# A change to a kernel

A Trainium2 kernel in raw Bass. Each change is traced through the code before it is run; then its result is given, and at the end why.

## The inputs

From the reference program:

~~~python
D_MODEL = 1024
BATCH = 1
SEQ = 512
DEPTH = 2
F32 = jnp.float32
N_BRANCH = 4
ROPE_THETA = 500000.0
NORM_EPS = 1e-6
Q_BLOCK = 128
NEG_INF = -1e30
GDN_HEADS = 4
GDN_DK = 64
GDN_DV = 64
GDN_CONV = 4
GDN_CHUNK = 64
MLA_HEADS = 4
MLA_Q_LORA = 256
MLA_KV_LORA = 128
MLA_NOPE = 64
MLA_ROPE = 32
MLA_DV = 64
RWKV_HEADS = 4
RWKV_DH = 64
RWKV_DECAY_LORA = 64
RWKV_AAA_LORA = 64
RWKV_GATE_LORA = 128
RWKV_GN_EPS = 64e-5
DSA_HEADS = 4
DSA_DH = 64
IDX_HEADS = 8
IDX_DH = 64
IDX_TOPK_MAX = 256
D_FF = 4 * D_MODEL
GDN_QKV = 2 * GDN_HEADS * GDN_DK + GDN_HEADS * GDN_DV
GDN_SPLITS = (GDN_QKV, GDN_HEADS, GDN_HEADS, GDN_HEADS * GDN_DV)
MLA_SPLITS = (MLA_Q_LORA, MLA_KV_LORA, MLA_ROPE)
RWKV_W = RWKV_HEADS * RWKV_DH
RWKV_SPLITS = (RWKV_W, RWKV_W, RWKV_W, RWKV_DECAY_LORA, RWKV_AAA_LORA, RWKV_GATE_LORA)
DSA_W = DSA_HEADS * DSA_DH
DSA_SPLITS = (IDX_HEADS * IDX_DH, IDX_DH, IDX_HEADS, DSA_W, DSA_W, DSA_W)
GATE_SPLITS = (D_MODEL,) * N_BRANCH
~~~

The reference program's inputs, by name, type and shape:

~~~text
x: float32 [1, 512, 1024]
positions: int32 [1, 512]
mix_norm_g: float32 [2, 1024]
w_in: float32 [2, 1024, 7920]
gdn_conv_w: float32 [2, 4, 768]
gdn_a_log: float32 [2, 4]
gdn_dt_bias: float32 [2, 4]
gdn_norm_g: float32 [2, 64]
mla_q_norm_g: float32 [2, 256]
mla_kv_norm_g: float32 [2, 128]
mla_w_uq: float32 [2, 256, 384]
mla_w_ukv: float32 [2, 128, 512]
rwkv_mu: float32 [2, 1024]
rwkv_w0: float32 [2, 256]
rwkv_w_w2: float32 [2, 64, 256]
rwkv_a0: float32 [2, 256]
rwkv_w_a2: float32 [2, 64, 256]
rwkv_w_g2: float32 [2, 128, 256]
rwkv_k_k: float32 [2, 256]
rwkv_k_a: float32 [2, 256]
rwkv_r_k: float32 [2, 4, 64]
rwkv_ln_w: float32 [2, 256]
rwkv_ln_b: float32 [2, 256]
w_out_gdn: float32 [2, 256, 1024]
w_out_mla: float32 [2, 256, 1024]
w_out_rwkv: float32 [2, 256, 1024]
w_out_dsa: float32 [2, 256, 1024]
w_o: float32 [2, 1024, 1024]
mlp_norm_g: float32 [2, 1024]
w_up: float32 [2, 1024, 4096]
w_down: float32 [2, 4096, 1024]
final_norm_g: float32 [1024]
~~~

## The kernel

This version passes the check below. Parts that the changes do not touch are left out, as marked.

~~~python
from contextlib import ExitStack
import numpy as np
import concourse.bass as bass
from concourse import mybir
ALU = mybir.AluOpType
ACT = mybir.ActivationFunctionType
F32 = mybir.dt.float32
F32R = mybir.dt.float32r
I32 = mybir.dt.int32
AX_X = mybir.AxisListType.X
P = 128
T = 512
# ... lines 13 to 15 left out
TT = T // P
C = 64
# ... lines 18 to 34 left out
OUT_RING = 6
SPLIT = 2
# ... lines 37 to 54 left out
UNITS = unit_list()
NU = len(UNITS)
# ... lines 57 to 105 left out
    at, cols = 0, []
# ... lines 107 to 122 left out
def build(nc, x_in, pos_in, wstream, par_in, const_in, tabs, x_dram, out):
    ctx = ExitStack()
    with ctx:
        def sb(name, shape, dt=F32):
            return ctx.enter_context(nc.sbuf_tensor(name, shape, dt))
        def sem(name):
            return ctx.enter_context(nc.semaphore(name))
        h_hi = sb("h_hi", [P, KT, T], F32R)
# ... lines 131 to 142 stand in the diff
        un_z = sb("un_z", [P, 2, 4 * C])
        pc = sb("pc", [P, 2, NC])
        ab = sb("ab", [P, TT, 16])
        gsm = sb("gsm", [P, 6, M])
        m8 = sb("m8", [P, 8])
        sml = sb("sml", [P, 16])
        att = sb("att", [P, 3, 4])
        AQ = 45
        with nc.sbuf_tensor("arena", [P, AQ * T], F32) as arena:
            pass
        parts = sb("parts", [P, 4, KT, T], F32R)
        def ar(q, shape, at=0):
            n = int(np.prod(shape))
            v = arena[:, q * T + at:q * T + at + n]
            if len(shape) == 1:
                return v
            names = " ".join("abcd"[:len(shape)])
            return v.rearrange(f"p ({names}) -> p {names}", **{k: s for k, s in zip("abcd", shape)})
        xT = ar(AQ - KT, (KT, T))
        def cst(name):
            a, w = CONST[name]
            return consts[:, a:a + w]
# ... lines 165 to 170 left out
        S, per, before, key = {}, {}, {}, {}
# ... lines 172 to 184 left out
        out_here = [sem(f"out_here{i}") for i in range(OUT_RING)]
# ... lines 186 to 199 left out
        for name, n in (
# ... lines 201 to 213 left out
            ("g_sq2", 1), ("g_gv", 2), ("g_gr", 1), ("g_gs", 1), ("g_out", 1),
            ("misc_in", 2), ("ab_in", 1),
            ("d_in", 8), ("d_vf", 2), ("d_v", 2), ("d_ik", 2), ("d_rot", 8), ("d_sc", 24), ("d_acc", 24), ("d_bias", 4),
            ("d_ss", 16), ("d_p", 16), ("d_pn", 16), ("d_pt", 16), ("d_o", 16), ("d_kz", 2),
            ("m_in", 2), ("m_sq", 1), ("m_nv", 2), ("m_rec", 1), ("m_rs", 1), ("m_c", 1), ("m_q", 4), ("m_k", 4), ("m_v", 2),
# ... lines 219 to 224 stand in the diff
        def at(l, name, k):
            return l * per[key[name]] + before[name] + k
# ... lines 227 to 253 left out
        def merges_to(g):
            return sum(UNITS[i % NU][0] == "merge" for i in range(g))
        block = ctx.enter_context(nc.Block())
        R = dict(
            rw=ar(0, (4, T + 1)), rm=ar(9, (8, T)), sw=ar(5, (2, T)), cs=ar(7, (2, T)), a=ar(35, (2, T)), g=ar(29, (2, T)),
            p=ar(17, (2, T)), pi=ar(19, (2, T)), pe=ar(21, (2, T)), kk=ar(23, (2, T)), tmp=ar(25, (2, T)),
            rt=ar(27, (2, T)), et=ar(0, (2, T)), bd=ar(31, (2, T)), kd=ar(33, (2, T)),
            bh=ar(39, (2, T)), kh=ar(41, (2, T)), bon=ar(43, (2, T)),
            e_tok=ar(17, (TT, 256)), b_tok=ar(19, (TT, 256)), k_tok=ar(21, (TT, 256)), v_tokz=ar(23, (TT, 2, 256)),
# ... lines 263 to 266 left out
        G = dict(
# ... lines 268 to 271 left out
            e_tok=ar(15, (TT, 256)), v_tok=ar(19, (TT, 256)), b_tok=ar(17, (TT, 256)),
            x=ar(25, (M, C)), y=ar(27, (M, C)), t=ar(29, (M, C)),
            wt=ar(0, (2, T)), up=ar(4, (TT, 256)), o=ar(7, (2, T)), sq2=ar(9, (2, T)),
            g_wide=ar(41, (M * C,)), b_wide=ar(43, (M * C,)),
        )
        conv_out = lambda c: mg[:, (c + 6) % 8, :]
# ... lines 278 to 288 stand in the diff
        xout = ar(0, (TT, D))
# ... lines 290 to 292 left out
        relu = ar(32, (2, T))
        relu2 = ar(34, (2, T))
# ... lines 295 to 302 left out
        def _(sp):
# ... lines 304 to 309 left out
            for g in range(L * NU):
# ... lines 311 to 314 left out
                if UNITS[u][0] == "merge":
                    n = merges_to(g)
                    if n >= OUT_RING:
                        sp.wait_ge(S["mg_done"], n - OUT_RING + 1)
                    sp.dma_start(out_ring[:, n % OUT_RING, :, :], wstream[g, :, KT * P:].rearrange("p (k n) -> p k n", n=P)).then_inc(out_here[n % OUT_RING], 16)
# ... lines 320 to 329 left out
            for half in range(2):
                cols = slice(half * D // 2, (half + 1) * D // 2)
                sp.wait_ge(S["o_tok"], TT * (half + 1))
# ... lines 333 to 335 left out
        def _(pool):
            pool.dma_start(par[:], par_in[0]).then_inc(par_here, 16)
            for g in range(L * NU):
                l, u = divmod(g, NU)
                pool.wait_ge(S["split_hi"], g + 1)
                for half in range(2):
                    ks = slice(4 * half, 4 * half + 4)
# ... lines 343 to 354 stand in the diff
                if UNITS[u] == ("merge", 3, 2):
                    pool.wait_ge(S["d_o"], at(l, "d_o", 16))
                    pool.dma_start(Mv["tab"], tabs[1].rearrange("k p t -> p k t")).then_inc(tab_m_here, 16)
                if UNITS[u] == ("up", 2) and l + 1 < L:
# ... lines 359 to 361 left out
        def _(pe):
            mm = nc.tensor.matmul
# ... lines 364 to 371 left out
            def split_product(g, b, hi, lo, sem_name=None, k0=0):
# ... lines 373 to 382 left out
            def feat_group(want, l, hi, lo, pool, done, sem_name=None, k0=0):
# ... lines 384 to 386 left out
                split_product(g, b, hi, lo, sem_name, k0).then_inc(a_full if pool == "a" else v_full, 1)
            def mean_square(l):
# ... lines 389 to 391 left out
                mm(b[:], cst("ones"), sums[1], start=True, stop=True).then_inc(v_full, 1)
# ... lines 393 to 405 left out
            def gates(l, br, i):
                numbers = []
                for j in range(2):
                    g = begin_unit(("merge", br, 2 * i + j), l)
                    numbers.append(merges_to(g))
                    b, reader, emptied = banks.next("a", "mg_sig")
# ... lines 412 to 430 stand in the diff
                    g = begin_unit(("merge", br, 2 * i + j), l)
                    numbers.append(merges_to(g))
# ... lines 433 to 515 left out
            def scan(l, x, V, fill):
                pe.wait_ge(S[x + "_s0"], at(l, x + "_s0", 1))
                pe.wait_ge(S[x + "_wt"], at(l, x + "_wt", 2))
                for c in range(NC):
                    t, par_ = divmod(c, 2)
                    rows = slice(par_ * C, (par_ + 1) * C)
# ... lines 522 to 556 left out
            def attention(l, x, q_of, k_of, v, fill):
                steps = [(qt, h) for qt in range(TT) for h in range(H)]
                for i in range(len(steps) + 3):
                    if i < len(steps):
                        qt, h = steps[i]
                        b, reader, emptied = banks.next("v", x + "_ss")
                        pe.wait_ge(reader, emptied)
                        mm(b[:, 0:(qt + 1) * P], q_of(h, qt), k_of(h, (qt + 1) * P), start=True, stop=True).then_inc(v_full, 1)
                    if 2 <= i < len(steps) + 2:
                        j = i - 2
                        qt, h = steps[j]
                        b, reader, emptied = banks.next("a", x + "_pt")
                        pe.wait_ge(reader, emptied)
                        pe.wait_ge(S[x + "_pn"], at(l, x + "_pn", j + 1))
                        for k in range(qt + 1):
                            ins = nc.tensor.transpose(b[:, k * P:(k + 1) * P], V_ss(x)[:, j % 4, k * P:(k + 1) * P], cst("ident"))
                        ins.then_inc(a_full, 1)
                    if i >= 3:
                        j = i - 3
                        qt, h = steps[j]
                        b, reader, emptied = banks.next("v", x + "_o")
                        pe.wait_ge(reader, emptied)
                        pe.wait_ge(S[x + "_pt"], at(l, x + "_pt", j + 1))
                        rows = slice((h % 2) * C, (h % 2 + 1) * C)
                        for k in range(qt + 1):
                            ins = mm(b[rows, 0:P], v[:, k, h * C:(h + 1) * C], V_pt(x)[:, j % 2, k, :],
                                     start=k == 0, stop=k == qt)
                        ins.then_inc(v_full, 1)
                    fill(i)
# ... lines 586 to 597 left out
            for l in range(L):
# ... lines 599 to 609 left out
                def low_rank(weights, act_tile):
                    for f in range(2):
                        b, reader, emptied = banks.next("a", "r_lora")
                        pe.wait_ge(reader, emptied)
                        mm(b[:], weights[:, f * P:(f + 1) * P], act_tile, start=True, stop=True).then_inc(a_full, 1)
# ... lines 615 to 651 left out
                block_sums(l, "r_sq2", 1, R["sq"], 2, "r_gv")
# ... lines 653 to 661 stand in the diff
                        b, reader, emptied = banks.next("a", "g_feat")
                        pe.wait_ge(reader, emptied)
                        for t in range(TT):
                            m = t * H + 2 * f
                            wide = G["g_wide" if src == "g" else "b_wide"][:, m * C:(m + 2) * C]
                            ins = mm(b[:, t * P:(t + 1) * P], wide, cst(rhs), start=True, stop=True)
                        ins.then_inc(a_full, 1)
                b, reader, emptied = banks.next("v", "g_gc")
                pe.wait_ge(reader, emptied)
# ... lines 671 to 678 stand in the diff
                pair_matrices(G["co"][:, 2:4, :], G["co"][:, 0:2, :], "g")
# ... lines 680 to 689 left out
                for i in range(10):
# ... lines 691 to 696 left out
                    if i == 1:
                        for nm in ("dup", "dup_rot"):
                            b, reader, emptied = banks.next("v", "d_ik")
                            pe.wait_ge(reader, emptied)
                            mm(b[:], cst(nm), misc[:, 1, :], start=True, stop=True).then_inc(v_full, 1)
                    if 2 <= i:
                        j = i - 2
                        src = Dv["iq"][:, j, :] if j < 4 else Dv["q"][:, j - 4, :] if j < 6 else Dv["k"][:, j - 6, :]
                        b, reader, emptied = banks.next("v", "d_rot")
                        pe.wait_ge(reader, emptied)
# ... lines 707 to 712 stand in the diff
                    for t2 in range(2):
                        for f in range(2):
                            t = 2 * half + t2
                            ins = nc.tensor.transpose(b[:, t2 * 256 + f * P:t2 * 256 + (f + 1) * P], Dv["vf"][:, f, t * P:(t + 1) * P], cst("ident"))
                    ins.then_inc(a_full, 1)
# ... lines 718 to 728 stand in the diff
                pe.wait_ge(S["d_kz"], at(l, "d_kz", 2))
# ... lines 730 to 738 stand in the diff
                for k in range(2):
                    ins = mm(b[:], cst("ones"), Mv["sq"][:, k, :], start=k == 0, stop=k == 1)
                ins.then_inc(v_full, 1)
# ... lines 742 to 748 stand in the diff
                    pe.wait_ge(reader, emptied)
                    for k in range(2):
                        ins = mm(b[0:96, :], pr("uq")[:, k * 384 + h * 96:k * 384 + (h + 1) * 96], Mv["cq"][:, k, :], start=k == 0, stop=k == 1)
                    ins.then_inc(a_full, 1)
                for h in range(H):
                    b, reader, emptied = banks.next("a", "m_k")
                    pe.wait_ge(reader, emptied)
                    mm(b[0:64, :], pr("ukv")[:, h * P:h * P + C], misc[:, 0, :], start=True, stop=True).then_inc(a_full, 1)
# ... lines 757 to 766 left out
                mm(b[0:96, :], cst("rot_m")[64:96, 0:96], misc[64:96, 1, :], start=True, stop=True).then_inc(v_full, 1)
                for h in range(H):
                    b, reader, emptied = banks.next("v", "m_rot")
# ... lines 770 to 776 stand in the diff
                pe.wait_ge(S["m_v"], at(l, "m_v", 2))
                numbers = []
                pieces = gate_pieces(l, 1, 0, numbers)
# ... lines 780 to 790 stand in the diff
                    else:
                        feat_group(("wo", i), l, mg_hi, mg_lo, "v", "wo_done")
                for q in range(QUARTERS + 1):
# ... lines 794 to 800 left out
                    if q >= 1:
                        for i in range(8):
                            hi, lo = up_hi[(q - 1) % 2], up_lo[(q - 1) % 2]
# ... lines 804 to 818 left out
        def _(act):
# ... lines 820 to 824 left out
            def invert(l, x, V, fill):
                for half in range(2):
                    act.wait_ge(a_full, filled.next())
                    b = filled.bank()
                    act_fn(V["t"][:, half * M // 2:(half + 1) * M // 2, :], bank_m(b), ACT.Copy).then_inc(S[x + "_ti"], 1)
                for n in range(len(LEVELS)):
                    fill(n)
            def tok(l, x, V, names):
                for nm in names:
                    for half in range(2):
                        act.wait_ge(a_full, filled.next())
                        b = filled.bank()
                        if nm == "v_tokz":
                            for p in range(2):
                                rows = slice(p * C, (p + 1) * C)
# ... lines 840 to 844 left out
            def after_inverse(l, x, V):
                for p_ in range(2):
# ... lines 847 to 849 left out
                    act_fn(wt[:, :, p_, :], bank_m(b), ACT.Copy).then_inc(S[x + "_wt"], 1)
                for half in range(2):
                    act.wait_ge(a_full, filled.next())
                    b = filled.bank()
                    act_fn(V["up"][:, 2 * half:2 * half + 2, :], b[:].rearrange("p (t n) -> p t n", n=256), ACT.Copy).then_inc(S[x + "_u"], 1)
            def outputs(l, x, V, fill):
                for c in range(NC):
                    act.wait_ge(a_full, filled.next())
                    b = filled.bank()
# ... lines 859 to 864 stand in the diff
                    b = filled.bank()
                    n = sigs[0]
                    if n >= 2:
                        act.wait_ge(S["mg_done"], n - 1)
# ... lines 869 to 874 stand in the diff
                    n = sigs[0] + (i == GATE_STEPS[11])
                    if n >= 2:
# ... lines 877 to 882 stand in the diff
                    n = sigs[0]
# ... lines 884 to 886 left out
            def split_next():
                g = units[0]
                if g < L * NU:
                    act.wait_ge(w_here[g % RING], 16 * (g // RING + 1))
                    act_fn(w_hi[:, g % SPLIT, :, :], ring[:, g % RING, :, :],
                           ACT.Copy).then_inc(S["split_hi"], 1)
# ... lines 893 to 897 left out
            def norm_root(l, parts=True):
                act.wait_ge(S["n_rec"], at(l, "n_rec", 1))
                act_fn(root, root, ACT.Sqrt).then_inc(S["n_rs"], 1)
                if parts:
                    for k in range(KT):
                        act.wait_ge(S["n_g"], at(l, "n_g", k + 1))
                        act_fn(h_hi[:, k, :], mg[:, k, :], ACT.Copy).then_inc(S["n_hi"], 1)
            def attention(l, x, V, fill):
                steps = [(qt, h) for qt in range(TT) for h in range(H)]
                for i in range(len(steps) + 3):
                    if i < len(steps):
                        qt, h = steps[i]
                        n = (qt + 1) * P
                        act.wait_ge(S[x + "_ss"], at(l, x + "_ss", i + 1))
                        act_fn(V["ss"][:, i % 4, 0:n], V["ss"][:, i % 4, 0:n], ACT.Exp, bias=att[:, 0, i % 4:i % 4 + 1], accum_out=att[:, 1, i % 4:i % 4 + 1]).then_inc(S[x + "_p"], 1)
                    if 2 <= i < len(steps) + 2:
                        j = i - 2
                        qt, h = steps[j]
                        act.wait_ge(a_full, filled.next())
                        b = filled.bank()
                        if j >= 2:
                            act.wait_ge(S[x + "_o"], at(l, x + "_o", j - 1))
                        act_fn(V["pt"][:, j % 2, 0:qt + 1, :], b[:, 0:(qt + 1) * P].rearrange("p (k n) -> p k n", n=P), ACT.Copy).then_inc(S[x + "_pt"], 1)
                    fill(i)
            split_next()
            split_next()
            for l in range(L):
# ... lines 925 to 963 left out
                act_fn(R["tmp"], R["tmp"], ACT.Sqrt).then_inc(S["r_l2s"], 1)
                take_rw(6)
                act.wait_ge(S["r_cum"], at(l, "r_cum", 1))
                act_fn(R["p"], R["cs"], ACT.Exp, scale=-DECAY).then_inc(S["r_dec"], 1)
                act_fn(R["pi"], R["cs"], ACT.Exp, scale=DECAY).then_inc(S["r_dec"], 1)
                act.wait_ge(S["r_ex"], at(l, "r_ex", 1))
                act_fn(R["pe"], R["sw"], ACT.Exp, scale=-DECAY).then_inc(S["r_dec"], 1)
                take_rw(7)
                for i in range(2):
                    act.wait_ge(a_full, filled.next())
                    b = filled.bank()
                    act_fn(misc[:, i, :], b[:], ACT.Copy).then_inc(S["misc_in"], 1)
# ... lines 976 to 978 left out
                act_fn(ab[:, :, :], b[:].rearrange("p (t n) -> p t n", n=P)[:, :, 96:112], ACT.Copy).then_inc(S["ab_in"], 1)
                for i in range(6):
                    act.wait_ge(a_full, filled.next())
                    b = filled.bank()
                    act_fn(G["ci"][:, i, :], b[:], ACT.Copy).then_inc(S["g_in"], 1)
# ... lines 984 to 993 left out
                for i in range(2):
                    act.wait_ge(a_full, filled.next())
                    b = filled.bank()
                    act_fn(G["zi"][:, i, :], b[:], ACT.Copy).then_inc(S["g_z"], 1)
# ... lines 998 to 1001 left out
# ... lines 1002 to 1007 stand in the diff
                act_fn(sml[:, 8:12], pr("a_log"), ACT.Exp).then_inc(S["g_t2"], 1)
                act.wait_ge(act_step, l + 1)
                act_fn(gsm[:, 1, :], gsm[:, 1, :], ACT.Ln, bias=1.0).then_inc(S["g_sp"], 1)
                for i in range(6):
# ... lines 1012 to 1015 left out
                    act_fn(dst, b[:], ACT.Exp if i < 4 else ACT.Copy).then_inc(S["g_feat"], 1)
# ... lines 1017 to 1029 left out
                def rectify(qt):
                    n = (qt + 1) * P
                    for h in range(8):
# ... lines 1033 to 1035 left out
                        if i >= 2:
                            act.wait_ge(S["d_acc"], at(l, "d_acc", i - 1))
# ... lines 1038 to 1043 stand in the diff
                        act_fn(G["sq2"], G["sq2"], ACT.Sqrt).then_inc(S["g_gs"], 1)
                    act.wait_ge(a_full, filled.next())
                    b = filled.bank()
                    dst = Dv["iq"][:, i, :] if i < 4 else Dv["q"][:, i - 4, :] if i < 6 else Dv["k"][:, i - 6, :]
                    act_fn(dst, b[:], ACT.Copy).then_inc(S["d_in"], 1)
                    split_next()
                for f in range(2):
                    act.wait_ge(a_full, filled.next())
                    b = filled.bank()
                    act_fn(Dv["vf"][:, f, :], b[:], ACT.Copy).then_inc(S["d_vf"], 1)
                    split_next()
                for half in range(2):
                    act.wait_ge(a_full, filled.next())
                    b = filled.bank()
                    act_fn(Dv["v"][:, 2 * half:2 * half + 2, :], b[:].rearrange("p (t n) -> p t n", n=256), ACT.Copy).then_inc(S["d_v"], 1)
                for qt in range(1, TT):
# ... lines 1060 to 1062 left out
                    if qt == 2:
                        for j in range(2):
                            act.wait_ge(a_full, filled.next())
                            b = filled.bank()
                            act_fn(Mv["cq"][:, j, :], b[:], ACT.Copy).then_inc(S["m_in"], 1)
# ... lines 1068 to 1073 stand in the diff
                act_fn(Mv["rs"], Mv["rs"], ACT.Sqrt).then_inc(S["m_rs"], 1)
                merge_sig(l)
                for h in range(H):
                    act.wait_ge(a_full, filled.next())
                    b = filled.bank()
                    act_fn(Mv["q"][0:96, h, :], b[0:96, :], ACT.Copy).then_inc(S["m_q"], 1)
                for h in range(H):
                    act.wait_ge(a_full, filled.next())
                    b = filled.bank()
                    act_fn(Mv["k"][0:64, h, :], b[0:64, :], ACT.Copy).then_inc(S["m_k"], 1)
                for half in range(2):
                    act.wait_ge(a_full, filled.next())
                    b = filled.bank()
# ... lines 1087 to 1092 stand in the diff
                    if i:
                        merge_sig(l)
                    for m in range(mg_tile, mg_tile + 2):
                        act.wait_ge(S["mg_done"], at(l, "mg_done", 24 + m + 1))
                        act_fn(mg_hi[:, m, :], mg[:, m, :], ACT.Copy).then_inc(S["mg_hi"], 1)
                    mg_tile += 2
                act.wait_ge(x_back, 16 * (l + 1))
                for m in range(8):
                    act.wait_ge(S["wo_done"], at(l, "wo_done", m + 1))
                    act_fn(h_hi[:, m, :], xT[:, m, :], ACT.Copy, scale=pr("mlp_g", m)).then_inc(S["n_hi"], 1)
# ... lines 1103 to 1123 left out
            for half in range(2):
                for t in range(TT):
                    act.wait_ge(a_full, filled.next())
                    b = filled.bank()
                    act_fn(xout[:, t, half * T:(half + 1) * T], b[:], ACT.Copy).then_inc(S["o_tok"], 1)
        @block.vector
        def _(dve):
# ... lines 1131 to 1146 left out
            MUL, ADD, SUB = ALU.mult, ALU.add, ALU.subtract
# ... lines 1148 to 1189 left out
            def invert(l, x, V, fill):
# ... lines 1191 to 1195 left out
                for n, s in enumerate(LEVELS):
# ... lines 1197 to 1205 left out
                    for ms in halves:
                        dve.wait_ge(v_full, filled.next())
                        b = filled.bank()
                        v.tensor_tensor(V["x"][:, ms, :], V["x"][:, ms, :], bank3(b, C), SUB).then_inc(S[x + "_x"], 1)
                    fill(n)
            def scan(l, x, V, fill):
# ... lines 1212 to 1214 left out
                for c in range(NC):
                    t, par_ = divmod(c, 2)
                    rows = slice(par_ * C, (par_ + 1) * C)
                    dve.wait_ge(v_full, filled.next())
                    b = filled.bank()
                    v.tensor_tensor(un_z[rows, par_, :], V["up"][rows, t, :], b[rows, 0:4 * C], SUB).then_inc(S[x + "_ws"], 1)
# ... lines 1221 to 1232 left out
            def merge(l, first=False):
                for _ in range(2):
                    n = merged[0]
                    m = n % 8
                    dve.wait_ge(v_full, filled.next())
                    b = filled.bank()
                    dve.wait_ge(S["mg_sig"], n + 1)
                    s = sg[:, n % 2, :]
                    if first:
                        v.tensor_tensor(mg[:, m, :], b[:], s, MUL).then_inc(S["mg_done"], 1)
                        dve.wait_ge(S["mg_done"], reached("mg_done"))
                    else:
                        tt(s, b[:], s, MUL)
# ... lines 1246 to 1252 stand in the diff
                        qt, h = steps[i]
                        n = (qt + 1) * P
                        dve.wait_ge(v_full, filled.next())
                        b = filled.bank()
                        if i >= 4:
                            dve.wait_ge(S[x + "_pt"], at(l, x + "_pt", i - 3))
                        ss = V["ss"][:, i % 4, 0:n]
                        stt(ss, b[:, 0:n], scale, bias(qt), MUL, ADD)
                        v.tensor_reduce(att[:, 0, i % 4:i % 4 + 1], ss, AX_X, ALU.max, negate=True).then_inc(S[x + "_ss"], 1)
                        reached(x + "_ss")
                    if 1 <= i <= len(steps):
                        j = i - 1
                        qt, h = steps[j]
                        n = (qt + 1) * P
                        dve.wait_ge(S[x + "_p"], at(l, x + "_p", j + 1))
                        link(v.reciprocal(att[:, 2, j % 4:j % 4 + 1], att[:, 1, j % 4:j % 4 + 1]))
                        ss = V["ss"][:, j % 4, 0:n]
                        v.tensor_scalar(ss, ss, att[:, 2, j % 4:j % 4 + 1], None, MUL).then_inc(S[x + "_pn"], 1)
                        reached(x + "_pn")
                    if i >= 3:
                        qt, h = steps[i - 3]
# ... lines 1274 to 1280 stand in the diff
            link(v.memset(misc[:], 0.0))
# ... lines 1282 to 1290 left out
            for l in range(L):
                dve.wait_ge(par_here, 16 * (l + 1))
                norm(l, "mix_g")
                if l == 0:
# ... lines 1295 to 1307 left out
                    for i in range(2):
# ... lines 1309 to 1311 left out
                        v.tensor_scalar(cos, cos, -2.0, 1.0, MUL, ADD).then_inc(S["tab"], 1)
                        dve.wait_ge(S["tab"], reached("tab"))
# ... lines 1314 to 1329 left out
                v.tensor_tensor(R["tmp"], R["kk"], R["kk"], MUL).then_inc(S["r_sq"], 1)
# ... lines 1331 to 1344 left out
                    v.tensor_scalar(R["tmp"][:, f, :], b[:], EPS, None, ADD).then_inc(S["r_l2"], 1)
# ... lines 1346 to 1357 left out
                    v.scalar_tensor_tensor(R["tmp"][:, f, :], k_[:, f, :], pr("r_k", f), r_[:, f, :], MUL, MUL).then_inc(S["r_bsq"], 1)
# ... lines 1359 to 1425 left out
                tt(R["o"], R["o"], R["sq"], MUL)
# ... lines 1427 to 1434 stand in the diff
                dve.wait_ge(S["ab_in"], at(l, "ab_in", 1))
                th = lambda i: gsm[:, i, :].rearrange("p (t h) -> p t h", h=H)
                tt(th(0), ab[:, :, 0:4], pr("dt").unsqueeze(1).to_broadcast([P, TT, H]), ADD)
# ... lines 1438 to 1490 left out
                v.reciprocal(G["sq2"], G["sq2"]).then_inc(S["g_gr"], 1)
# ... lines 1492 to 1498 stand in the diff
                link(v.memset(Dv["ikz"], 0.0))
                dve.wait_ge(v_full, filled.next())
                b = filled.bank()
                for hp in range(2):
                    hr = slice(hp * C, (hp + 1) * C)
                    ins = v.tensor_tensor(Dv["ikz"][hr, hp, :], b[hr, :], cos[hr, :], MUL)
# ... lines 1505 to 1508 left out
                v.tensor_tensor(Dv["tmp"], b[:], sin, MUL).then_inc(S["d_ik"], 1)
# ... lines 1510 to 1513 left out
                def select(qt):
# ... lines 1515 to 1528 left out
                    src = sc
                    for r in range(TOPK // 8):
                        link(v.max(m8[:], src))
                        if r < TOPK // 8 - 1:
                            link(v.match_replace(wk, m8[:], src, -3e38))
                            src = wk
# ... lines 1535 to 1541 left out
                    v.tensor_scalar(Dv["bias"][:, qt, 0:n], gt, -NEG, NEG, MUL, ADD).then_inc(S["d_bias"], 1)
                    dve.wait_ge(S["d_bias"], reached("d_bias"))
                for i in range(8):
                    if i == 4:
                        select(1)
                    x_ = Dv["iq"][:, i, :] if i < 4 else Dv["q"][:, i - 4, :] if i < 6 else Dv["k"][:, i - 6, :]
                    dve.wait_ge(v_full, filled.next())
                    b = filled.bank()
                    tt(Dv["tmp"], b[:], sin, MUL)
                    tt(x_, x_, cos, MUL)
                    v.tensor_tensor(x_, x_, Dv["tmp"], ADD).then_inc(S["d_rot"], 1)
                    dve.wait_ge(S["d_rot"], reached("d_rot"))
# ... lines 1554 to 1565 stand in the diff
                link(v.memset(Mv["bias"], 0.0))
                v.tensor_copy(Mv["bias"][:, 3 * P:T], cst("causal")).then_inc(S["m_bias"], 1)
                dve.wait_ge(S["m_bias"], reached("m_bias"))
                dve.wait_ge(S["m_in"], at(l, "m_in", 2))
                tt(Mv["sq"][:, 0:2, :], Mv["cq"], Mv["cq"], MUL)
                v.tensor_tensor(Mv["sq"][:, 2, :], misc[:, 0, :], misc[:, 0, :], MUL).then_inc(S["m_sq"], 1)
# ... lines 1572 to 1576 left out
                v.tensor_scalar(Mv["rs"][:, 0, :], b[:], 1.0 / 256, EPS, MUL, ADD).then_inc(S["m_nv"], 1)
# ... lines 1578 to 1580 left out
                v.tensor_scalar(Mv["rs"][:, 1, :], b[:], 1.0 / 128, EPS, MUL, ADD).then_inc(S["m_nv"], 1)
                dve.wait_ge(S["m_nv"], reached("m_nv"))
                v.reciprocal(Mv["rs"], Mv["rs"]).then_inc(S["m_rec"], 1)
# ... lines 1584 to 1587 left out
                v.scalar_tensor_tensor(misc[:, 0, :], misc[:, 0, :], pr("kv_g", 0), Mv["rs"][:, 1, :], MUL, MUL).then_inc(S["m_c"], 1)
# ... lines 1589 to 1592 left out
                v.tensor_tensor(Mv["tmp"][rp, :], b[rp, :], sin, MUL).then_inc(S["m_krb"], 1)
                dve.wait_ge(S["m_krb"], reached("m_krb"))
                tt(Mv["kr"][rp, :], misc[rp, 1, :], cos, MUL)
                for h in range(H):
                    v.tensor_tensor(Mv["k"][rp, h, :], Mv["kr"][rp, :], Mv["tmp"][rp, :], ADD).then_inc(S["m_kr"], 1)
                    dve.wait_ge(S["m_kr"], reached("m_kr"))
                for h in range(H):
                    dve.wait_ge(v_full, filled.next())
                    b = filled.bank()
                    tt(Mv["tmp"][rp, :], b[rp, :], sin, MUL)
                    x_ = Mv["q"][rp, h, :]
                    tt(x_, x_, cos, MUL)
# ... lines 1605 to 1611 stand in the diff
                    if i >= 1:
                        for m in range(2 * i - 2, 2 * i):
                            dve.wait_ge(S["mg_hi"], at(l, "mg_hi", m + 1))
                            v.tensor_tensor(mg_lo[:, m, :], mg[:, m, :], mg_hi[:, m, :].bitcast(F32), SUB).then_inc(S["mg_lo"], 1)
# ... lines 1616 to 1627 left out
                for q in range(QUARTERS + 1):
                    if q < QUARTERS:
                        for i in range(8):
# ... lines 1631 to 1635 left out
                            v.tensor_tensor(up_lo[q % 2][:, i, :], relu2[:, n % 2, :], up_hi[q % 2][:, i, :].bitcast(F32), SUB).then_inc(S["up_done"], 1)
# ... lines 1637 to 1648 left out
def stream_layout(w):
# ... lines 1650 to 1653 left out
    for l in range(L):
        wi = w["w_in"][l]
        for u, unit in enumerate(UNITS):
# ... lines 1657 to 1674 left out
            elif kind == "merge":
                br = unit[1]
# ... lines 1677 to 1690 left out
        at, n = PAR[name]
# ... lines 1692 to 1711 left out
def kernel(**inputs):
# ... lines 1713 to 1715 left out
    arrays = {
        "in_x": np.ascontiguousarray(w["x"][0]),
        "in_pos": np.ascontiguousarray(w["positions"][0]),
        "in_w": stream_layout(w),
# ... lines 1720 to 1726 stand in the diff
    out = nc.dram_tensor("out_x", (T, D), F32, kind="ExternalOutput").ap()
# ... lines 1728 to 1730 left out
~~~

## The check

Each version is built for the chip and then run in the instruction-level simulator with its race detector on. The run must end, and the outputs must be finite and agree with the reference within bounds. A version can fail by a data race, a semaphore race, a deadlock, NaN or inf, wrong values, a read of memory that it has not written, or a refusal by the build. The simulator fills memory that was never written with NaN and refuses most reads of bytes that still belong to an earlier tile.

## Change 1, to the kernel above

~~~diff
--- before.py
+++ after.py
@@ -131,12 +131,16 @@
         h_lo = sb("h_lo", [P, KT, T], F32R)
         mg = sb("mg", [P, KT, T])
         ring = sb("ring", [P, RING, KT, P])
-        out_ring = sb("out_ring", [P, OUT_RING, 2, P])
+        out_hi = sb("out_hi", [P, OUT_RING, 2, P], F32R)
+        with nc.sbuf_tensor("out_ring", [P, OUT_RING, 2, P], F32) as out_ring:
+            pass
+        out_lo = sb("out_lo", [P, OUT_RING, 2, P], F32R)
         w_hi = sb("w_hi", [P, SPLIT, KT, P], F32R)
         w_lo = sb("w_lo", [P, SPLIT, KT, P], F32R)
         consts = sb("consts", [P, NCONST])
         par = sb("par", [P, NPAR])
-        yo = sb("yo", [P, 2, 2, T])
+        y_hi = sb("y_hi", [P, 2, T], F32R)
+        y_lo = sb("y_lo", [P, 2, T], F32R)
         misc = sb("misc", [P, 2, T])
         sg = sb("sg", [P, 2, T])
         s_z = sb("s_z", [P, 2, 2, C])
@@ -219,6 +223,7 @@
             ("m_rot", 4), ("m_kr", 4), ("m_krb", 1),
             ("m_bias", 1),
             ("m_ss", 16), ("m_p", 16), ("m_pn", 16), ("m_pt", 16), ("m_o", 16),
+            ("y_hi", 8), ("y_lo", 8), ("ow_hi", 32), ("ow_lo", 32),
             ("mg_sig", 32), ("mg_raw", 4), ("mg_done", 32), ("mg_hi", 8), ("mg_lo", 8), ("wo_done", 8), ("up_relu", 32), ("up_sq", 32), ("up_hi", 32), ("up_done", 32), ("g_zs", 1), ("r_s0", 1), ("g_s0", 1), ("down_done", 8 * QUARTERS),
         ):
             ev(name, n)
@@ -278,11 +283,11 @@
         Dv = dict(
             rl=ar(0, (2, T)), sc=ar(2, (T,)), wk=ar(3, (T,)), gt=ar(4, (T,)), eq=ar(5, (T,)), cum=ar(6, (T,)), bias=ar(7, (TT, T)),
             ss=ar(11, (4, T)), iq=ar(15, (4, T)), q=ar(19, (2, T)), k=ar(21, (2, T)), vf=ar(23, (2, T)), pt=ar(23, (2, TT, P)),
-            v=ar(25, (TT, 256)), tab=ar(27, (2, T)), ikz=ar(29, (2, T)), kz=ar(31, (2, 2, T)), tmp=ar(35, (T,)),
+            v=ar(25, (TT, 256)), tab=ar(27, (2, T)), ikz=ar(29, (2, T)), kz=ar(31, (2, 2, T)), tmp=ar(35, (T,)), y=ar(39, (2, T)),
         )
         Mv = dict(
             cq=ar(37, (2, T)), sq=ar(2, (3, T)), rs=ar(5, (2, T)), q=ar(7, (4, T)), k=ar(11, (4, T)), v=ar(15, (TT, 256)),
-            tab=ar(17, (2, T)), tmp=ar(19, (T,)), bias=ar(20, (T,)), kr=ar(21, (T,)),
+            tab=ar(17, (2, T)), y=ar(28, (2, T)), tmp=ar(19, (T,)), bias=ar(20, (T,)), kr=ar(21, (T,)),
             ss=ar(22, (4, T)), pt=ar(26, (2, TT, P)),
         )
         xin = ar(0, (TT, D))
@@ -343,12 +348,17 @@
                     raw = ring[:, g % RING, ks, :]
                     ins = nc.gpsimd.tensor_tensor(w_lo[:, g % SPLIT, ks, :], raw, w_hi[:, g % SPLIT, ks, :].bitcast(F32), ALU.subtract)
                 ins.then_inc(S["split_lo"], 1)
+                if g >= SPLIT and UNITS[(g - SPLIT) % NU][0] == "merge":
+                    n = merges_to(g - SPLIT)
+                    pool.wait_ge(S["ow_hi"], n + 1)
+                    slot = n % OUT_RING
+                    nc.gpsimd.tensor_tensor(out_lo[:, slot, :, :], out_ring[:, slot, :, :], out_hi[:, slot, :, :].bitcast(F32), ALU.subtract).then_inc(S["ow_lo"], 1)
                 if g == 3:
                     for i in range(2):
                         pool.wait_ge(S["tab"], i + 1)
                         pool.dma_start(tabs[i, 0], POS["cos"][:, i, :]).then_inc(tab_out, 16)
                         pool.dma_start(tabs[i, 1], POS["sin"][:, i, :]).then_inc(tab_out, 16)
-                if UNITS[u] == ("ds", 0):
+                if UNITS[u] == ("ds", 1):
                     pool.wait_ge(tab_out, 64)
                     pool.wait_ge(S["g_u"], at(l, "g_u", 2))
                     pool.dma_start(Dv["tab"], tabs[0].rearrange("k p t -> p k t")).then_inc(tab_d_here, 16)
@@ -412,19 +422,19 @@
                     pe.wait_ge(reader, emptied)
                     split_product(g, b, h_hi, h_lo).then_inc(a_full, 1)
                 return numbers
-            def merge(l, br, slot, i, output=None):
-                numbers = gates(l, br, i)
-                if output:
-                    pe.wait_ge(S[output], at(l, output, per[output]))
-                merge_outputs(slot, numbers)
-            def merge_outputs(slot, numbers):
-                for j in range(2):
+            def merge(l, br, i):
+                merge_outputs(gates(l, br, i))
+            def merge_outputs(numbers):
+                for n in numbers:
                     b, reader, emptied = banks.next("v", "mg_done")
                     pe.wait_ge(reader, emptied)
-                    n = numbers[j]
-                    pe.wait_ge(out_here[n % OUT_RING], 16 * (n // OUT_RING + 1))
+                    pe.wait_ge(S["ow_lo"], n + 1)
+                    hi, lo = out_hi[:, n % OUT_RING], out_lo[:, n % OUT_RING]
                     for k in range(2):
-                        ins = mm(b[:], out_ring[:, n % OUT_RING, k, :], yo[:, slot, k, :], start=k == 0, stop=k == 1)
+                        mm(b[:], hi[:, k, :], y_hi[:, k, :], start=k == 0, stop=False)
+                        mm(b[:], hi[:, k, :], y_lo[:, k, :], start=False, stop=False)
+                    for k in range(2):
+                        ins = mm(b[:], lo[:, k, :], y_hi[:, k, :], start=False, stop=k == 1)
                     ins.then_inc(v_full, 1)
             def gate_pieces(l, br, i, numbers):
                 for j in range(2):
@@ -653,9 +663,9 @@
                 block_sums(l, "g_sq", 1, G["sq"], 4, "g_l2")
                 numbers = gates(l, 2, 0)
                 more = gates(l, 2, 1)
-                pe.wait_ge(S["r_out"], at(l, "r_out", 1))
-                merge_outputs(0, numbers)
-                merge_outputs(0, more)
+                pe.wait_ge(S["y_lo"], at(l, "y_lo", 2))
+                merge_outputs(numbers)
+                merge_outputs(more)
                 pe.wait_ge(S["g_g"], at(l, "g_g", 2))
                 for src, rhs in (("g", "upto"), ("g", "after"), ("b", "ident")):
                     for f in range(2):
@@ -671,8 +681,8 @@
                 mm(b[:, 0:M], cst("upto"), gsm[:, 4, :], start=True, stop=True).then_inc(v_full, 1)
                 for half in range(2):
                     chunk_products("v", "g_row", half, G["g_of"], lambda m, p_: cst("upto")[quarter(p_), quarter(p_)])
-                merge(l, 2, 0, 2)
-                merge(l, 2, 0, 3)
+                merge(l, 2, 2)
+                merge(l, 2, 3)
                 pe.wait_ge(S["g_prep"], at(l, "g_prep", 1))
                 transposes((G["et"], G["vb"], G["bh"]), "g")
                 pair_matrices(G["co"][:, 2:4, :], G["kb"], "g")
@@ -707,6 +717,7 @@
                         pe.wait_ge(S["d_in"], at(l, "d_in", j + 1))
                         mm(b[:], cst("rot_d"), src, start=True, stop=True).then_inc(v_full, 1)
                 pe.wait_ge(S["d_vf"], at(l, "d_vf", 2))
+                pe.wait_ge(S["y_lo"], at(l, "y_lo", 4))
                 for half in range(2):
                     b, reader, emptied = banks.next("a", "d_v")
                     pe.wait_ge(reader, emptied)
@@ -718,11 +729,11 @@
                 for qt in range(1, TT):
                     if qt > 1:
                         index_scores(qt)
-                    merge(l, 0, 1, qt - 1)
+                    merge(l, 0, qt - 1)
                     if qt == 2:
                         for i in range(2):
                             feat_group(("cq", i), l, h_hi, h_lo, "a", "m_in")
-                merge(l, 0, 1, 3)
+                merge(l, 0, 3)
                 numbers = []
                 pieces = gate_pieces(l, 3, 0, numbers)
                 pe.wait_ge(S["d_rot"], at(l, "d_rot", 8))
@@ -730,9 +741,9 @@
                 attention(l, "d", lambda h, qt: Dv["q"][:, h // 2, qt * P:(qt + 1) * P],
                           lambda h, n: Dv["kz"][:, h // 2, h % 2, 0:n], Dv["v"], lambda i: next(pieces) if i in GATE_STEPS else None)
                 more = gates(l, 3, 1)
-                pe.wait_ge(S["d_o"], at(l, "d_o", 16))
-                merge_outputs(0, numbers)
-                merge_outputs(0, more)
+                pe.wait_ge(S["y_lo"], at(l, "y_lo", 6))
+                merge_outputs(numbers)
+                merge_outputs(more)
                 pe.wait_ge(S["m_sq"], at(l, "m_sq", 1))
                 b, reader, emptied = banks.next("v", "m_nv")
                 pe.wait_ge(reader, emptied)
@@ -742,7 +753,7 @@
                 b, reader, emptied = banks.next("v", "m_nv")
                 pe.wait_ge(reader, emptied)
                 mm(b[:], cst("ones"), Mv["sq"][:, 2, :], start=True, stop=True).then_inc(v_full, 1)
-                merge(l, 3, 0, 2)
+                merge(l, 3, 2)
                 pe.wait_ge(S["m_c"], at(l, "m_c", 1))
                 for h in range(H):
                     b, reader, emptied = banks.next("a", "m_q")
@@ -770,7 +781,7 @@
                     pe.wait_ge(reader, emptied)
                     pe.wait_ge(S["m_q"], at(l, "m_q", h + 1))
                     mm(b[0:96, :], cst("rot_m")[0:96, 0:96], Mv["q"][0:96, h, :], start=True, stop=True).then_inc(v_full, 1)
-                merge(l, 3, 0, 3)
+                merge(l, 3, 3)
                 pe.wait_ge(S["m_rot"], at(l, "m_rot", 4))
                 pe.wait_ge(S["m_kr"], at(l, "m_kr", 4))
                 pe.wait_ge(S["m_k"], at(l, "m_k", 4))
@@ -780,11 +791,11 @@
                 attention(l, "m", lambda h, qt: Mv["q"][0:96, h, qt * P:(qt + 1) * P],
                           lambda h, n: Mv["k"][0:96, h, 0:n], Mv["v"], lambda i: next(pieces) if i in GATE_STEPS else None)
                 more = gates(l, 1, 1)
-                pe.wait_ge(S["m_o"], at(l, "m_o", 16))
-                merge_outputs(1, numbers)
-                merge_outputs(1, more)
+                pe.wait_ge(S["y_lo"], at(l, "y_lo", 8))
+                merge_outputs(numbers)
+                merge_outputs(more)
                 for i in range(2, 4):
-                    merge(l, 1, 1, i)
+                    merge(l, 1, i)
                 for i in range(8):
                     if i == 0:
                         feat_group(("wo", i), l, mg_hi, mg_lo, "v", "wo_done", "mg_lo", at(l, "mg_lo", 0))
@@ -859,6 +870,15 @@
                     act_fn(V["o"][:, :, c * C:(c + 1) * C], b[:, 0:P].rearrange("p (f n) -> p f n", n=C), ACT.Copy).then_inc(S[x + "_o"], 1)
                     fill(c)
             sigs = [0]
+            def split_out(n):
+                slot = n % OUT_RING
+                act.wait_ge(out_here[slot], 16 * (n // OUT_RING + 1))
+                act_fn(out_hi[:, slot, :, :], out_ring[:, slot, :, :], ACT.Copy).then_inc(S["ow_hi"], 1)
+            def high_output(l, src, need, k, branch):
+                act.wait_ge(S[need], at(l, need, k))
+                act.wait_ge(S["mg_done"], at(l, "mg_done", 8 * branch))
+                for f in range(2):
+                    act_fn(y_hi[:, f, :], src[:, f, :], ACT.Copy).then_inc(S["y_hi"], 1)
             def merge_sig(l):
                 for _ in range(2):
                     act.wait_ge(a_full, filled.next())
@@ -869,6 +889,7 @@
                     act_fn(sg[:, n % 2, :], b[:], ACT.Sigmoid).then_inc(S["mg_sig"], 1)
                     sigs[0] += 1
                     split_next()
+                    split_out(n)
             def piecewise_sig(l, i):
                 if i in (GATE_STEPS[5], GATE_STEPS[11]):
                     act.wait_ge(f_full, filled_f.next())
@@ -877,6 +898,7 @@
                         act.wait_ge(S["mg_done"], n - 1)
                     act_fn(sg[:, n % 2, :], filled_f.bank()[:], ACT.Copy).then_inc(S["mg_raw"], 1)
                     split_next()
+                    split_out(n)
             def late_sig(l):
                 act.wait_ge(S["mg_raw"], filled_f.n)
                 for _ in range(2):
@@ -1002,6 +1024,7 @@
                 act.wait_ge(S["r_gr"], at(l, "r_gr", 1))
                 act_fn(R["sq"], R["sq"], ACT.Sqrt).then_inc(S["r_gs"], 1)
                 merge_sig(l)
+                high_output(l, R["o"], "r_out", 1, 0)
                 merge_sig(l)
                 act.wait_ge(S["g_t1"], at(l, "g_t1", 1))
                 act_fn(gsm[:, 1, :], gsm[:, 1, :], ACT.Exp).then_inc(act_step, 1)
@@ -1038,6 +1061,7 @@
                         act_fn(Dv["rl"][:, i % 2, 0:n], b[:, 0:n], ACT.Relu).then_inc(S["d_sc"], 1)
                 for i in range(8):
                     if i == 7:
+                        high_output(l, G["o"], "g_out", 1, 1)
                         rectify(1)
                     if i == 2:
                         act.wait_ge(S["g_gr"], at(l, "g_gr", 1))
@@ -1068,6 +1092,7 @@
                             split_next()
                 merge_sig(l)
                 attention(l, "d", Dv, lambda i: piecewise_sig(l, i))
+                high_output(l, Dv["y"], "d_o", 16, 2)
                 late_sig(l)
                 merge_sig(l)
                 act.wait_ge(S["m_rec"], at(l, "m_rec", 1))
@@ -1087,6 +1112,7 @@
                     act_fn(Mv["v"][:, 2 * half:2 * half + 2, :], b[:].rearrange("p (t n) -> p t n", n=256), ACT.Copy).then_inc(S["m_v"], 1)
                 merge_sig(l)
                 attention(l, "m", Mv, lambda i: piecewise_sig(l, i))
+                high_output(l, Mv["y"], "m_o", 16, 3)
                 late_sig(l)
                 mg_tile = 0
                 for i in range(4):
@@ -1246,7 +1272,11 @@
                         v.tensor_tensor(mg[:, m, :], mg[:, m, :], s, ADD).then_inc(S["mg_done"], 1)
                         dve.wait_ge(S["mg_done"], reached("mg_done"))
                     merged[0] += 1
-            def attention(l, x, V, scale, bias, slot, fill):
+            def low_output(l, src, branch):
+                for f in range(2):
+                    dve.wait_ge(S["y_hi"], at(l, "y_hi", 2 * branch + f + 1))
+                    v.tensor_tensor(y_lo[:, f, :], src[:, f, :], y_hi[:, f, :].bitcast(F32), SUB).then_inc(S["y_lo"], 1)
+            def attention(l, x, V, scale, bias, fill):
                 steps = [(qt, h) for qt in range(TT) for h in range(H)]
                 for i in range(len(steps) + 3):
                     if i < len(steps):
@@ -1274,7 +1304,7 @@
                         dve.wait_ge(v_full, filled.next())
                         b = filled.bank()
                         rows = slice((h % 2) * C, (h % 2 + 1) * C)
-                        v.tensor_copy(yo[rows, slot, h // 2, qt * P:(qt + 1) * P], b[rows, 0:P]).then_inc(S[x + "_o"], 1)
+                        v.tensor_copy(V["y"][rows, h // 2, qt * P:(qt + 1) * P], b[rows, 0:P]).then_inc(S[x + "_o"], 1)
                         dve.wait_ge(S[x + "_o"], reached(x + "_o"))
                     fill(i)
             link(v.memset(un_z[:], 0.0))
@@ -1427,8 +1457,9 @@
                 for f in range(2):
                     ts(R["o"][:, f, :], R["o"][:, f, :], pr("ln_w", f), pr("ln_b", f), MUL, ADD)
                 tt(R["o"], R["o"], R["bon"], ADD)
-                v.tensor_tensor(yo[:, 0, :, :], R["o"], R["g"], MUL).then_inc(S["r_out"], 1)
+                v.tensor_tensor(R["o"], R["o"], R["g"], MUL).then_inc(S["r_out"], 1)
                 dve.wait_ge(S["r_out"], reached("r_out"))
+                low_output(l, R["o"], 0)
                 link(v.reciprocal(G["rs"][:, 2:4, :], G["rs"][:, 2:4, :]))
                 merge(l, True)
                 merge(l, True)
@@ -1492,7 +1523,7 @@
                 dve.wait_ge(S["g_gr"], reached("g_gr"))
                 dve.wait_ge(S["g_gs"], at(l, "g_gs", 1))
                 stt(G["o"], G["o"], pr("gdn_g", 0), G["sq2"], MUL, MUL)
-                v.tensor_tensor(yo[:, 1, :, :], G["o"], G["z"], MUL).then_inc(S["g_out"], 1)
+                v.tensor_tensor(G["o"], G["o"], G["z"], MUL).then_inc(S["g_out"], 1)
                 dve.wait_ge(S["g_out"], reached("g_out"))
                 dve.wait_ge(tab_d_here, 16 * (l + 1))
                 cos, sin = Dv["tab"][:, 0, :], Dv["tab"][:, 1, :]
@@ -1554,12 +1585,14 @@
                 for hp in range(2):
                     v.tensor_scalar(Dv["kz"][:, :, hp, :], Dv["k"], hm[hp], None, MUL).then_inc(S["d_kz"], 1)
                     dve.wait_ge(S["d_kz"], reached("d_kz"))
+                low_output(l, G["o"], 1)
                 for qt in range(1, TT):
                     if qt > 1:
                         select(qt)
                     merge(l)
                 merge(l)
-                attention(l, "d", Dv, C ** -0.5, lambda qt: Dv["bias"][:, qt, 0:(qt + 1) * P] if qt else cst("causal"), 0, lambda i: None)
+                attention(l, "d", Dv, C ** -0.5, lambda qt: Dv["bias"][:, qt, 0:(qt + 1) * P] if qt else cst("causal"), lambda i: None)
+                low_output(l, Dv["y"], 2)
                 dve.wait_ge(tab_m_here, 16 * (l + 1))
                 rp = slice(64, 96)
                 cos, sin = Mv["tab"][rp, 0, :], Mv["tab"][rp, 1, :]
@@ -1605,7 +1638,8 @@
                     v.tensor_tensor(x_, x_, Mv["tmp"][rp, :], ADD).then_inc(S["m_rot"], 1)
                     dve.wait_ge(S["m_rot"], reached("m_rot"))
                 merge(l)
-                attention(l, "m", Mv, 96 ** -0.5, lambda qt: Mv["bias"][:, (3 - qt) * P:T], 1, lambda i: None)
+                attention(l, "m", Mv, 96 ** -0.5, lambda qt: Mv["bias"][:, (3 - qt) * P:T], lambda i: None)
+                low_output(l, Mv["y"], 3)
                 for i in range(5):
                     if i < 4:
                         merge(l)
@@ -1720,7 +1754,7 @@
         "in_par": par_layout(w),
         "in_const": CONST_ARRAY,
     }
-    nc = bacc.Bacc("TRN2", target_bir_lowering=False, num_devices=1)
+    nc = bacc.Bacc("TRN2", target_bir_lowering=False, num_devices=1, dynamic_dma_scratch_size=8192)
     aps = [nc.dram_tensor(n, a.shape, mybir.dt.from_np(a.dtype), kind="ExternalInput").ap() for n, a in arrays.items()]
     tabs = nc.dram_tensor("tabs", (2, 2, P, T), F32, kind="Internal").ap()
     x_dram = nc.dram_tensor("x_dram", (P, KT, T), F32, kind="Internal").ap()
~~~

### Trace

1. Hunks in order.
- Allocation: `out_hi` is new. `out_ring` is allocated and released, then `out_lo` takes its bytes. `yo` becomes `y_hi` and `y_lo`.
- Events: `y_hi`, `y_lo`, `ow_hi`, `ow_lo`.
- Views: `Dv["y"]` at block 39, `Mv["y"]` at block 28.
- Pool: `out_lo` is computed two units after a merge unit; the table load moves from `("ds", 0)` to `("ds", 1)`.
- PE: `merge_outputs` waits `ow_lo` and issues six matmuls per unit; the callers wait `y_lo` 2, 4, 6, 8.
- ACT: `split_out` follows each gate, and `high_output` appears four times.
- DVE: `low_output` appears four times; attention writes `V["y"]`; the rwkv and gdn outputs stay in `R["o"]` and `G["o"]`.
- Build: `dynamic_dma_scratch_size=8192`.

2. Space. `out_hi` adds 6*2*128*4 = 6144 bytes per partition. `out_lo` shares the bytes of `out_ring`, and `y_hi` plus `y_lo` take 4096 + 4096, equal to the old `yo` at 8192. The scratch setting is 8192, against the 16 KiB scratch the Trainium skill's SBUF page names. Growth is therefore smaller than what is released.

3. Does the aliasing of `out_lo` on `out_ring` damage raw weights? Shapes and element size match, so slot n covers the same bytes. Pool executes out_lo = out_ring - out_hi element on element, after `pool.wait_ge(S["ow_hi"], n + 1)`, which follows ACT's read. Nobody reads the raw slot later. SP refills slot n%6 only after `S["mg_done"], n - OUT_RING + 1`; for n = 6 that is 1, so merge 0 has been consumed. ACT rewrites `out_hi` only after `out_here[slot]` reaches 16*(n//6+1), behind that same DMA. The rings are in order.

4. Can Pool, ACT and PE lock on `ow_lo`? Branch 2, units m0..m3, n = 0..3. Sig 0 runs `split_next()` (unit m0+2) and `split_out(0)`; sig 1 does m0+3 and `split_out(1)`. PE can finish `gates(l, 2, 1)`. Pool at m0+2 issues `w_lo`, then `out_lo` 0; at m0+3, `out_lo` 1. PE passes `ow_lo` 1 and 2. Sig 2 waits `mg_done` 1, which arrives, and splits m0+4, so `out_lo` 2 follows. For the eighth gdn merge, if the ds units come next, its `out_lo` is issued at `("ds", 1)`, before the moved wait on `g_u`. At `("merge", 3, 2)` Pool issues `out_lo` for (3, 0), then waits `d_o` 16; attention needs no `ow_lo`. Unit (3, 3) follows afterwards. The order of UNITS is left out, but no cycle shows.

5. Branch 0 output. DVE multiplies into `R["o"]`, increments `r_out`, waits, then enters `low_output`. ACT does one `merge_sig`, then `high_output` with `r_out`, and `mg_done` at 32*l. DVE waits `y_hi` 1 and 2 and writes `y_lo`. PE needs `y_lo` 2 before its outputs, and ACT's second `merge_sig` needs those outputs. The first `merge_sig` needs only the gates, which PE issues before its wait. Between `r_out` and `y_lo` the printed lines show no arena write: ACT writes `sg`, `w_hi`, `out_hi` and `y_hi`. This one is safe.

6. Branch 1 output: how long must `G["o"]` live now? `o=ar(7,(2,T))` is blocks 7 and 8. Formerly `g_out` moved the product into `yo`. Now ACT reads it at i == 7 of its ds loop, and DVE reads it in `low_output(l, G["o"], 1)` after the `kz` loop. What else lies there? `bias=ar(7,(TT,T))` in Dv is blocks 7 to 10, so `bias[:, 1, 0:256]` is the first 256 columns of block 8, exactly `G["o"][:, 1, 0:256]`.

7. Who writes it first? The DVE stream after `g_out`: ikz; rotations i = 0..3; at i == 4, `select(1)`; rotations 4..7; `d_kz` twice; then `low_output`. Within `select`, the unconditional line `v.tensor_scalar(Dv["bias"][:, qt, 0:n], gt, -NEG, NEG, MUL, ADD)` with qt = 1, n = 256 stores 0 where `gt` is 1 and -1e30 where it is 0. The following wait on `d_bias` makes it land. So `low_output` reads its source after the overwrite on every schedule.

8. Is the ACT read affected as well? ACT runs `high_output` then `rectify(1)` at i == 7, and `select(1)` consumes what `rectify(1)` yields (its waits are left out). So `y_hi` most likely holds the correct values, and the overwrite comes after it. The overwrite and the bad read are both on DVE with a wait between, so the detector has no unordered pair to report there. The bytes were written and belong to the one arena tensor, so no unwritten read arises.

9. Values. For f = 1, columns 0..255, `y_lo` = bias - y_hi. For query tokens 128..255 over 256 keys, keys after the query are not allowed, so many entries are -1e30. PE adds hi * y_lo over 128 partitions, so the branch term has magnitude around 1e28 to 1e30. DVE multiplies by a sigmoid and adds into `mg`. `wo` carries that into the residual stream. The next mean square needs the square of about 1e28, near 1e56, beyond the fp32 limit of 3.4e38. The squared relu of an unscaled `h_hi` would overflow likewise. Inf appears on the way; if the reciprocal turned it to zero, the residual itself would still be enormous.

10. Does a deadlock intervene earlier? PE waits `y_lo` 4 before the `d_v` transposes. DVE needs `y_hi` 4, given at ACT's i == 7, and all rotations, which PE issued in its loop of 10. `select(1)` depends on `rectify(1)`, whose `index_scores(1)` lines are not printed but precede this wait if the unchanged order holds. ACT's `mg_done` 8 was reached in the eight gdn merges. The stream proceeds.

11. Remaining places. `Dv["y"]` in blocks 39 and 40 is clear of `cq` at 37 and 38. `Mv["y"]` in 28 and 29 is clear of `pt` at 26 and 27. Both are split directly after their attention, with waits on `d_o` 16 and `m_o` 16. Both halves of an SBUF subtraction start at partition 0. PE accumulation starts with k = 0 then `start=False`; at k = 1 the line has `start=k == 0`, false, so the sum survives.

12. Weighing. The certain fault is the late `low_output(l, G["o"], 1)`, which takes select's -1e30 mask for half of one output tile. It breaks no ordering and no ownership rule, so it should surface numerically. With 1e28 or more entering a square, inf is forecast first, with merely wrong finite values as the alternative.

Verdict before the run: it produces NaN or inf (chance of passing: 4 in 100).

### Result

The version produced NaN or inf.

~~~text
NonfiniteError: dt.float32@arena_set+18944:[[23040, 128], [1, 512]]_acted has 32768 nonfinite elements, 50%
~~~

## Trying a fix

Steps 6 and 7 found it. 18944 is 37*512, `xT[:, 0, :]`; `_acted` likely marks a left-out squaring ACTIVATE. The 32768 elements, 50%, are 128 partitions by 256 columns, matching the mask over `G["o"][:, 1, 0:256]` and step 9's overflow.

~~~diff
--- before.py
+++ after.py
@@ -1575,4 +1575,5 @@
                 for i in range(8):
                     if i == 4:
+                        low_output(l, G["o"], 1)
                         select(1)
                     x_ = Dv["iq"][:, i, :] if i < 4 else Dv["q"][:, i - 4, :] if i < 6 else Dv["k"][:, i - 6, :]
@@ -1586,5 +1587,4 @@
                     v.tensor_scalar(Dv["kz"][:, :, hp, :], Dv["k"], hm[hp], None, MUL).then_inc(S["d_kz"], 1)
                     dve.wait_ge(S["d_kz"], reached("d_kz"))
-                low_output(l, G["o"], 1)
                 for qt in range(1, TT):
                     if qt > 1:
~~~

DVE now reads `G["o"]` before `select(1)` writes the mask, and its wait on `y_hi` puts ACT's read first too. ACT issues `high_output` just before `rectify(1)`, on which `select(1)` likely waits already, so no new cycle is expected. `y_lo` 4 reaches PE earlier, and no space is added. The remaining risk is a fault that the overflow hid, such as reuse of `R["o"]` or `Dv["y"]` in left-out lines. A pass is likely. Chance of passing: 85 in 100.

The patched version passed the check.

The patched version passed, which bears out steps 6 and 7. It was not run on a chip. The patch cures the fault: both reads of `G["o"]` now precede the mask, and the hi/lo split is kept whole. It gives up no printed overlap, if `select(1)` already waits for `rectify(1)`, a guess at left-out lines, as is the squaring ACTIVATE.

## Why change 1 failed

The rule that decides the case comes from the code: a live value must be read before its bytes are reused. Before the change the product went into `yo`, outside the arena, so `bias` could take the blocks over as soon as `g_out` was reached. The change lengthened the life of `G["o"]` past that point.

A chip would be harmed too: the wait on `d_bias` orders the late read after the overwrite, so it would compute the same garbage (not run).

The trace in hindsight. The forecast was right. Steps 6 and 7 decided it and hold. The result settles step 9's doubt between inf or NaN and large finite values, and its count fits all 256 token columns. Causality masks only columns 129 to 255, so top-k probably dropped keys too; `TOPK` is not printed. Step 4 rested on the unseen order of `UNITS`, step 5 on the unseen place of `R["o"]`, steps 8 and 10 on unseen waits in `select` and `index_scores`. Step 9's two squares were guesses at left-out lines, and those lines may scale the product before the relu is squared. Steps 4 and 10 misname the first eight merges as gdn merges: they carry the rwkv output `R["o"]` under branch 2, and gdn's own merges, under branch 0, come after PE's wait on `y_lo` 4. The misnaming changes neither step's conclusion. The patched version keeps the code of steps 4 and 5, and its pass shows no second fault.

To carry over. When a change drops a separate output buffer and reads the result later from a shared arena, list every view over those blocks and place each write to them against the last new read, including writes on the same engine that a wait already orders before the read, which a race check does not report.
